# A change to a kernel

A Trainium2 kernel in raw Bass. Each change is traced through the code before it is run; then its result is given, and at the end why.

## The inputs

From the reference program:

~~~python
D_MODEL = 1024
BATCH = 1
SEQ = 2048
DEPTH = 1
DEC_BATCH = 1
DEC_SEQ = 32
PAST_LEN = 1024
CHUNK = 64
MIX_WIDTH = D_MODEL
D_POOL = MIX_WIDTH // 2
POOL_WINDOWS = (2, 4, 8, 16)
POOL_GROUPS = len(POOL_WINDOWS)
POOL_GC = D_POOL // POOL_GROUPS
POOL_HIST = max(POOL_WINDOWS) - 1
D_ATTN = MIX_WIDTH - D_POOL
HEAD_DIM = 64
N_HEADS = D_ATTN // HEAD_DIM
N_KV_HEADS = 2
KV_GROUP = N_HEADS // N_KV_HEADS
N_IDX_HEADS = 8
D_IDX = 32
TOPK_MAX = 256
Q_BLOCK = 128
NUM_BUCKETS = 32
MAX_DISTANCE = 1024
EPS = 1e-6
ATTN_SCALE = HEAD_DIM ** -0.5
INDEX_SCALE = (D_IDX ** -0.5) * (N_IDX_HEADS ** -0.5)
_IN_SIZES = (D_POOL, D_POOL, N_HEADS * HEAD_DIM, N_KV_HEADS * HEAD_DIM, N_KV_HEADS * HEAD_DIM,
             N_IDX_HEADS * D_IDX, D_IDX, N_IDX_HEADS, D_ATTN)
IN_COLS = sum(_IN_SIZES)
_SPLITS = tuple(int(s) for s in np.cumsum(_IN_SIZES)[:-1])
kernel_name = "hybrid_pool_dsa_streaming_step"
_drawn_inputs = setup_inputs
def setup_inputs(seed: int = 0) -> dict:
    key = jax.random.key(seed)
    ks = jax.random.split(key, 16)
    f32 = jnp.float32
    return {
        "x_prompt": jax.random.normal(ks[0], (BATCH, SEQ, D_MODEL), f32),
        "x_sample": jax.random.normal(ks[1], (DEC_BATCH, DEC_SEQ, D_MODEL), f32),
        "cache_k": jax.random.normal(ks[2], (DEPTH, DEC_BATCH, PAST_LEN, N_KV_HEADS, HEAD_DIM), f32),
        "cache_v": jax.random.normal(ks[3], (DEPTH, DEC_BATCH, PAST_LEN, N_KV_HEADS, HEAD_DIM), f32),
        "cache_kidx": jax.random.normal(ks[4], (DEPTH, DEC_BATCH, PAST_LEN, D_IDX), f32),
        "state_pool": jax.random.normal(ks[5], (DEPTH, DEC_BATCH, POOL_HIST, D_POOL), f32),
        "rel_bias": 0.5 * jax.random.normal(ks[6], (NUM_BUCKETS, N_HEADS), f32),
        "g_pre": 1.0 + 0.01 * jax.random.normal(ks[7], (DEPTH, D_MODEL), f32),
        "w_in": jax.random.normal(ks[8], (DEPTH, D_MODEL, IN_COLS), f32) * D_MODEL ** -0.5,
        "w_pool": jax.random.normal(ks[9], (DEPTH, POOL_GROUPS, POOL_GC, POOL_GC), f32) * POOL_GC ** -0.5,
        "pool_scale": 1.0 + 0.01 * jax.random.normal(ks[10], (DEPTH, D_POOL), f32),
        "w_out": jax.random.normal(ks[11], (DEPTH, MIX_WIDTH, D_MODEL), f32) * MIX_WIDTH ** -0.5,
        "g_post": 1.0 + 0.01 * jax.random.normal(ks[12], (DEPTH, D_MODEL), f32),
    }
def setup_inputs(seed=0):
    import zlib
    import numpy as np
    out = dict(_drawn_inputs(seed))
    spreads = {}
    factors = {}
    for name, (base, spread) in spreads.items():
        noise = np.random.default_rng([zlib.crc32(name.encode()), seed]).standard_normal(out[name].shape)
        drawn = base * np.exp(spread * noise) if base else spread * noise
        out[name] = __import__('jax').numpy.asarray(drawn.astype(out[name].dtype))
    for name, factor in factors.items():
        out[name] = (out[name] * factor).astype(out[name].dtype)
    return out
~~~

## The kernel

This version passes the check below. Parts that the changes do not touch are left out, as marked.

~~~python
from contextlib import ExitStack
import numpy as np
import concourse.bass as bass
from concourse import mybir
ALU = mybir.AluOpType
ACT = mybir.ActivationFunctionType
AX = mybir.AxisListType
F32 = mybir.dt.float32
F32R = mybir.dt.float32r
BF16 = mybir.dt.bfloat16
F16 = mybir.dt.float16
I32 = mybir.dt.int32
U32 = mybir.dt.uint32
P = 128
D = 1024
DC = D // P
SEQ, DEC, PAST = 2048, 32, 1024
CHUNK = 64
NPT = SEQ // P
ST = NPT
NT = NPT + 1
TOKENS = NT * P
DPOOL, NG = 512, 4
HIST = 15
UOFF = 16
NH, HD, NKV, GRP = 8, 64, 2, 4
NIH, DI = 8, 32
TOPK = 256
NBUCKETS = 32
EPS = 1e-6
ATTN_SCALE = HD ** -0.5
INDEX_SCALE = (DI ** -0.5) * (NIH ** -0.5)
C_U, C_GA, C_Q, C_K, C_V, C_QI, C_KI, C_WI, C_GB = 0, 512, 1024, 1536, 1664, 1792, 2048, 2080, 2088
COLS = 2600
BASE = {"GB": C_GB, "Q": C_Q, "GA": C_GA, "U": C_U}
FIRST_ORDER = [(kind, g) for g in range(4) for kind in ("GB", "Q", "GA", "U")]
LAST_ORDER = [(kind, g) for g in range(4) for kind in ("U", "GA")] + [(kind, g) for g in range(4) for kind in ("GB", "Q")]
GROUP = DC * P
TMW = C_GB - C_K
BIAS_TILES = 6
BIAS_W = BIAS_TILES * P
GLEN = BIAS_W + P - 1
MASKED = -1e30
KEPT = -1.0
UNSEEN = -2.0
LEAST = -3e38
ZOOM_AT = 16
ALL_ROUNDS = 26
EXPONENT = 0x7F800000
INVERSE = float(254 << 23)
MAGIC = float(0x5F3759DF)
EARLY = range(TOPK // P, 8)
SHARED = range(4, 8)
def search_pieces(t):
    first, n = (ZOOM_AT, 1) if t in SHARED else (0, 4)
    return [(r, min(r + n, ALL_ROUNDS)) for r in range(first, ALL_ROUNDS, n)]
BLOCKS = [(0, 4), (4, 4), (8, 4), (12, 2), (14, 3)]
SHARES = {4: [4, 4, 4, 4], 2: [8, 8], 3: [3, 3, 10]}
def key_tiles(t):
    return t + 1 if t < NPT else PAST // P + 1
def place_of(t):
    return t if t < NPT else PAST // P
def score_chunks(t):
    n = key_tiles(t) * P
    return [(a, min(a + 1024, n)) for a in range(0, n, 1024)]
def phase1_steps():
    steps = [("N", 0), ("WT",), ("N", 1)]
    unscaled = list(FIRST_ORDER)
    def scale(n):
        while unscaled and n:
            steps.append(("WG", *unscaled.pop(0)))
            n -= 1
    inside = {}
    pending = []
    found, sharing, closing, seeking, chosen = [], [], [], [], set()
    def spread(k):
        for _ in range(min(k, len(pending))):
            steps.append(pending.pop(0))
    def project(step, left, rounds=2):
        k = -(-len(pending) // left) if left > 0 else 0
        pieces = [pending.pop(0) for _ in range(min(k, len(pending), 2 * DC if step[0] == "TM" else DC))]
# ... lines 82 to 91 left out
    def seek():
        take_up()
        if seeking:
            steps.append(seeking.pop(0))
            if steps[-1][0] == "SM":
                chosen.add(steps[-1][1])
            take_up()
    def free(t):
        return t - 2 < EARLY[0] or t - 2 in chosen
    def take_up():
        while found and found[0] not in SHARED and free(found[0]):
            t = found.pop(0)
            steps.append(("SL", t))
            seeking.extend([("SP", t, *piece) for piece in search_pieces(t)] + [("SM", t)])
# ... lines 106 to 122 left out
    def pool_part():
        while windows:
            steps.append(("PD", *windows[0]))
            short.append(("PL", *windows.pop(0)))
    def transposes(t):
        short.extend(("TR", t, part) for part in range(3))
    def settle():
        while short:
            steps.append(short.pop(0))
    def scores(t):
        return [("I", t, h, c) for c in range(len(score_chunks(t))) for h in range(NIH)] if t >= TOPK // P else []
    for b, (t0, nt) in enumerate(BLOCKS):
        last = b == len(BLOCKS) - 1
# ... lines 136 to 217 left out
def build(nc, A):
    ctx = ExitStack()
    with ctx:
        keep = {}
        def sb(stack, name, shape, dt):
            return stack.enter_context(nc.sbuf_tensor(name, shape, dt))
        def sem(name):
            return ctx.enter_context(nc.semaphore(name))
        def dram(name, shape, dt=F32):
            return nc.dram_tensor(name, shape, dt, kind="Internal").ap()
# ... lines 228 to 238 left out
        loaded = {name: ctx.enter_context(nc.semaphore(name)) for name in ("eb_in", "v_in", "S_in0")}
# ... lines 240 to 243 left out
        loaded |= {name: ctx.enter_context(nc.semaphore(name)) for name in ("qh_in0", "qh_in1", "ql_in0")}
        unit = sb(ctx, "unit", [P, NT], F32)
        banks = [ctx.enter_context(nc.psum_tensor(f"bank{i}", [P, 512], F32)) for i in range(4)]
        wide = [ctx.enter_context(nc.psum_tensor(f"wide{i}", [P, 1024], F32)) for i in range(2)]
# ... lines 248 to 270 left out
    def __init__(self, sb, st, tiles, keys):
        self.above = sb(st, f"above{keys}", [P, keys], BF16)
        self.reach = sb(st, f"reach{keys}", [P, keys], BF16)
        self.cand, self.cnt, self.side, self.room, self.lo, self.hi = (
            sb(st, f"search{keys}_{i}", [P, tiles], F32) for i in range(6))
class Slot:
    def __init__(self, B, i):
        self.above, self.reach = B.above, B.reach
        self.cand, self.cnt, self.side, self.room, self.lo, self.hi = (
            x[:, i:i + 1] for x in (B.cand, B.cnt, B.side, B.room, B.lo, B.hi))
def half_width(r):
    return 2.0 ** -r
def normalise(dve, done, n, B, scores, units):
    for s, unit in zip(scores, units):
        dve.tensor_scalar(s, s, unit, None, ALU.mult).then_inc(done, 1)
    dve.memset(B.cand[:, 0:len(scores)], 0.0).then_inc(done, 1)
    return n + len(scores) + 1
def recentre(dve, done, n, B, scores):
    m = len(scores)
    dve.wait_ge(done, n)
    for i, s in enumerate(scores):
        dve.tensor_scalar(s, s, B.cand[:, i:i + 1], None, ALU.subtract).then_inc(done, 1)
    dve.wait_ge(done, n + m)
    dve.memset(B.cand[:, 0:m], 0.0).then_inc(done, 1)
    return n + m + 1
def halve(dve, done, n, B, scores, first, last):
    m = len(scores)
    for r in range(first, last):
# ... lines 299 to 314 left out
def choose(dve, done, n, B, i, s, parts=(0, 1, 2)):
    def link(ins):
        nonlocal n
        ins.then_inc(done, 1)
        n += 1
    half = half_width(ALL_ROUNDS - 1)
    col = slice(i, i + 1)
    w = s.shape[1]
    dve.wait_ge(done, n)
    if 0 in parts:
        link(dve.tensor_scalar(B.lo[:, col], B.cand[:, col], half, None, ALU.subtract))
        link(dve.tensor_scalar(B.hi[:, col], B.cand[:, col], half, None, ALU.add))
        dve.wait_ge(done, n)
        link(dve.tensor_scalar(B.above[:, 0:w], s, B.hi[:, col], None, ALU.is_gt, ALU.add, accum_out=B.cnt[:, col]))
        link(dve.tensor_scalar(B.reach[:, 0:w], s, B.lo[:, col], None, ALU.is_ge))
        dve.wait_ge(done, n)
        link(dve.tensor_scalar(B.room[:, col], B.cnt[:, col], -1.0, float(TOPK), ALU.mult, ALU.add))
# ... lines 332 to 340 left out
def homes(home):
    EB = home[:, 0:6 * GROUP].rearrange("p (h n) -> p h n", h=NH)
    S0 = home[:, 6 * GROUP:8 * GROUP]
    wout = home[:, 8 * GROUP:16 * GROUP].rearrange("p (c n) -> p c n", c=DC)
    vx = home[:, 16 * GROUP:16 * GROUP + NPT * 3 * HD].rearrange("p (j a d) -> p j a d", j=NPT, a=3)
    ma = home[:, 16 * GROUP + NPT * 3 * HD:16 * GROUP + NPT * 3 * HD + 2 * NG * P]\
        .rearrange("p (i g n) -> p i g n", i=2, g=NG)
    return EB, S0, wout, vx, ma
def load_q_tile(sp, out, part, t, came):
    both = part[:, t].rearrange("(k d) j n -> d k (j n)", k=NKV)
    for half in range(2):
        sp.dma_start(out[half * HD:(half + 1) * HD].rearrange("p k j n -> p k (j n)"), both).then_inc(came, 16)
def phase1(nc, A, sb, sem, identf, identb, k2, home, loaded, unit, xs, first_q, banks, wide, q_dram, gb_dram, ma_dram,
           s_dram, m_dram, g_dram, k_dram):
    steps, inside = phase1_steps()
    in_projection = {piece for pieces in inside.values() for piece in pieces}
    fa, fg, fd, fi = number(steps)
    norm_order = {s[1]: i for i, s in enumerate(x for x in steps if x[0] == "N")}
    pool_order = {s[1:]: i for i, s in enumerate(x for x in steps if x[0] == "PL")}
    with ExitStack() as st:
        WT = home[:, 16 * GROUP:16 * GROUP + DC * TMW].rearrange("p (c n) -> p c n", c=DC)
        WG = {part: home[:, i * GROUP:(i + 1) * GROUP].rearrange("p (c n) -> p c n", c=DC)
              for i, part in enumerate(LAST_ORDER)}
        EB, S0, wout, vx, ma = homes(home)
        rows_at = -(-nc.sbuf_base // 32) * 32
        sb(st, "rows_home", [P, 2 * DPOOL + 8], F32)
        rows = nc.alloc_sbuf_tensor_at("rows", [HIST, 2, DPOOL], F32, offset=rows_at)
        G = nc.alloc_sbuf_tensor_at("G", [NH, GLEN], F32, offset=rows_at)
# ... lines 369 to 386 left out
        S = sb(st, "S", [P, 2, 1024], F32)
# ... lines 388 to 391 left out
        U = sb(st, "U", [P, NG, UOFF + 512], F32)
        win = sb(st, "win", [P, 2, UOFF + 512], F32)
        B = Search(sb, st, 1, key_tiles(EARLY[-1]) * P)
# ... lines 395 to 442 left out
        g_stores = [s for s in steps if s[0] in ("GB", "PL")]
        g_slot = {s: i for i, s in enumerate(g_stores)}
        q_slot = {s: i for i, s in enumerate(x for x in steps if x[0] == "Q")}
        tm_order = {s[1]: i for i, s in enumerate(x for x in steps if x[0] == "TM")}
        scaled_at = {part: k + 1 for k, part in enumerate(FIRST_ORDER)}
        last_block = len(BLOCKS) - 1
        def width(b):
            return BLOCKS[b][1] * P if b < len(BLOCKS) - 1 else 2 * P + DEC
        def span(b):
            return width(b) if b < len(BLOCKS) - 1 else 2 * P + UOFF + DEC
        def place_in_block(t):
            return P * (t - max(t0 for t0, _ in BLOCKS if t0 <= t))
        def index_keys(t):
            return kiT if t < NPT else kiTs
        chunk_order = {(t, c): i for i, (t, c) in enumerate(
            (t, c) for t in range(TOPK // P, NT) for c in range(len(score_chunks(t))))}
        def chunks_to(t):
            return sum(len(score_chunks(u)) for u in range(TOPK // P, t + 1))
        def stores_of(i, n):
            return 16 * len(range(i, n, 2))
        def loads_of(t):
            return 16 * len(range(EARLY[0] + (t - EARLY[0]) % 2, t + 1, 2))
        def shared_by(t, r, part):
            return (1 + 3 * ZOOM_AT) * (t - SHARED[0]) + 1 + 3 * r + part
        with nc.Block() as block:
            @block.sync
            def _(sp):
                def load_x(i, t):
                    if i >= 3:
                        prev = [u for u in norm_order if norm_order[u] == i - 3][0]
                        sp.wait_ge(fa_full, fa["H", prev, 1] + 1)
                    if t == ST:
                        sp.wait_ge(x_zeroed, 1)
                        sp.dma_start(xs[0:DEC, i % 3, :], A["x_sample"][0]).then_inc(x_in[i % 3], 16)
                    else:
                        sp.dma_start(xs[:, i % 3, :], A["x_prompt"][0, t * P:(t + 1) * P, :]).then_inc(x_in[i % 3], 16)
                order = sorted(norm_order, key=norm_order.get)
                load_x(0, order[0])
                sp.dma_start(gpre[:], A["g_pre"]).then_inc(gpre_in, 16)
# ... lines 482 to 488 left out
                load_x(2, order[2])
                for k, part in enumerate(FIRST_ORDER):
                    if k == 2:
                        load_x(3, order[3])
# ... lines 493 to 506 left out
                def load_ck(j):
                    if j >= 2:
                        sp.wait_ge(ck_split, j - 1)
                    sp.dma_start(ck[:, j % 2, 0:NKV * HD], A["cache_k"][0, 0, j * P:(j + 1) * P].rearrange("t k d -> t (k d)"))\
                      .then_inc(ck_in[j % 2], 16)
                    sp.dma_start(ck[:, j % 2, NKV * HD:], A["cache_kidx"][0, 0, j * P:(j + 1) * P])\
                      .then_inc(ck_in[j % 2], 16)
                load_ck(0)
                load_ck(1)
                def store_keys(j):
                    sp.wait_ge(kst_full, j + 1)
                    sp.dma_start(k_dram[:, :, j * P:(j + 1) * P].rearrange("k p n -> p k n"), kst[:, j % 2])\
                      .then_inc(ks_out[j % 2], 16)
# ... lines 520 to 637 left out
            def _(pool):
# ... lines 639 to 649 left out
                for s in steps:
# ... lines 651 to 655 left out
                    elif s[0] == "PD":
                        b, g = s[1:]
                        w = 2 << g
                        T = span(b)
# ... lines 660 to 669 left out
                        step, level = 1, 0
                        while step < w:
                            a = UOFF - (w - 2 * step)
                            dst = win[:, level % 2, :]
# ... lines 674 to 687 left out
                        fin = src[:, UOFF:UOFF + T]
                        pool.tensor_scalar(fin, fin, 1.0 / w, None, ALU.mult).then_inc(win_chain, 1)
                        chain += 1
                        pool.wait_ge(win_chain, chain)
# ... lines 692 to 703 left out
            def _(act):
                def bias_row():
                    act.wait_ge(g_full, 1)
                    act.wait_ge(nfar_done, 1)
                    act.activation(G[:, 0:512], banks[2][0:NH, :], ACT.Exp, bias=nfar[:]).then_inc(g_exp, 1)
                    act.activation(G[:, 512:GLEN], banks[3][0:NH, 0:GLEN - 512], ACT.Exp, bias=nfar[:])\
                       .then_inc(g_exp, 1)
                def store_parts(j):
                    if j >= 2:
                        act.wait_ge(ks_out[j % 2], 16 * (j // 2))
                    return act.activation(kst[:, j % 2].rearrange("p k n -> p (k n)"), banks[3][:, 0:NKV * P], ACT.Copy)\
                              .then_inc(kst_full, 1)
                def turn(k):
                    if k - 1 in low_parts:
                        act.wait_ge(fa_free, k)
                low_parts = {fa[x] for x in steps if x[0] == "Q"}
                norms = rounds = 0
                for s in steps:
# ... lines 722 to 780 left out
                    elif s[0] == "TM":
                        t = s[1]
                        o = tm_order[t]
                        for part, (a, b) in enumerate(((0, 256), (256, 552))):
                            k = fa["TM", t, part]
                            turn(k)
# ... lines 787 to 801 left out
                    elif s[0] == "U":
# ... lines 803 to 808 left out
                        if b == len(BLOCKS) - 1:
                            act.activation(U[:, g, 2 * UOFF + 2 * P:2 * UOFF + 2 * P + DEC], banks[k % 2][:, 2 * P:T], ACT.Copy)
                            T = 2 * P
                        act.activation(U[:, g, UOFF:UOFF + T], banks[k % 2][:, 0:T], ACT.Copy).then_inc(fa_free, 1)
                    elif s[0] in ("GB", "GA"):
                        k = fg[s]
                        T = width(s[1])
# ... lines 816 to 870 left out
            def _(pe):
                def fa_bank(key):
                    k = fa[key]
                    if k >= 2:
                        pe.wait_ge(fa_free, k - 1)
                    return banks[k % 2]
                def fd_bank(key):
                    k = fd[key]
                    if k >= 1:
                        pe.wait_ge(fd_free, k)
                    else:
                        pe.wait_ge(g_exp, 2)
                    return banks[3]
                def contract(out, stationary, moving, pieces=(), by_row_block=None):
                    for c in range(DC):
                        if by_row_block is not None:
                            pe.wait_ge(by_row_block, c + 1)
                        mm = pe.matmul(out, stationary(c), moving(c), start=(c == 0), stop=(c == DC - 1))
                        if c < DC - 1:
                            for piece in pieces[c * len(pieces) // (DC - 1):(c + 1) * len(pieces) // (DC - 1)]:
                                if piece[0] == "I":
                                    score(*piece)
                                else:
                                    aside(*piece)
                    return mm
                def score(_, t, h, c):
                    k = fi["I", t, h, c]
                    a, b = score_chunks(t)[c]
                    if k >= 2:
                        pe.wait_ge(fi_free, k - 1)
                    pe.wait_ge(fd_free, fd["TR", t, 2] + 1)
                    for x in range(a, b, 512):
                        y = min(x + 512, b)
                        mm = pe.matmul(wide[k % 2][:, x - a:y - a], qiT[:, t % 2, h, :], index_keys(t)[:, x:y],
                                       start=True, stop=True)
                    mm.then_inc(fi_full, 1)
                def aside(*s):
# ... lines 908 to 930 left out
                    elif s[0] == "PL":
                        b, g = s[1:]
                        T = width(b)
# ... lines 934 to 937 left out
                        if b == len(BLOCKS) - 1:
                            pe.matmul(bank[:, 2 * P:T], wpool[:, g, :], fin[:, 2 * P + UOFF:2 * P + UOFF + DEC], start=True,
                                      stop=True)
                            T = 2 * P
# ... lines 942 to 947 left out
                for s in steps:
# ... lines 949 to 959 left out
                    elif s[0] == "TM":
                        t = s[1]
                        tt = place_in_block(t)
                        for part, (a, b) in enumerate(((C_K, C_QI), (C_QI, C_GB))):
                            bank = fa_bank(("TM", t, part))
                            pe.wait_ge(fa_free, last_h + 1)
                            pieces = inside[s][part * len(inside[s]) // 2:(part + 1) * len(inside[s]) // 2]
                            contract(bank[:, 0:b - a], lambda c: hT[:, c, tt:tt + P], lambda c: WT[:, c, a - C_K:b - C_K],
                                     pieces, wt_scaled if t == 0 and part == 0 else None).then_inc(fa_full, 1)
                    elif s[0] in ("Q", "GA", "U", "GB"):
                        b, g = s[1:]
                        T = width(b)
# ... lines 972 to 991 left out
                    elif s[0] == "NP":
                        bank = fd_bank(s)
                        last = UOFF + 2 * P + (UOFF + DEC) * s[1]
                        for g in range(NG):
                            pe.wait_ge(fa_free, fa["U", len(BLOCKS) - 1, g] + 1)
                            tr = pe.transpose(bank[0:HIST, g * P:(g + 1) * P], U[:, g, last - HIST:last], identf[:])
                        tr.then_inc(fd_full, 1)
                    elif s[0] in ("TR", "CK", "PL") and s not in in_projection:
# ... lines 1000 to 1003 left out
            def _(dve):
                n = 0
                splits = 0
                def split_high(parts, src):
                    dve.tensor_copy(parts[:, :, 0, :].bitcast(F32R), src).then_inc(dve_chain, 1)
                def split_low(parts, src):
                    return dve.tensor_tensor(parts[:, :, 1, :], src, parts[:, :, 0, :], ALU.subtract)
                for s in steps:
                    if s[0] == "N":
# ... lines 1013 to 1015 left out
                        n = inverse_root(dve, dve_chain, n, small[:, 0:1], small[:, 1:2], small[:, 2:3],
                                         ss[:, t:t + 1], 1.0 / D)
                        dve.tensor_scalar(xs[:, i % 3, :], xs[:, i % 3, :], small[:, 1:2], None, ALU.mult)\
                           .then_inc(h_ready, 1)
                    elif s[0] == "WT":
                        dve.wait_ge(g_full, 1)
                        dve.tensor_scalar(nfar[:], banks[3][0:NH, GLEN - 513:GLEN - 512], -1.0, None, ALU.mult)\
                           .then_inc(nfar_done, 1)
                        dve.wait_ge(gpre_in, 16)
                        for c in range(DC):
                            dve.wait_ge(wt_in[c], 16)
                            dve.tensor_scalar(WT[:, c, :], WT[:, c, :], gpre[:, c:c + 1], None, ALU.mult)\
                               .then_inc(wt_scaled, 1)
                    elif s[0] == "WG":
# ... lines 1030 to 1034 left out
                        if k == 12:
                            dve.wait_ge(small_in, 48)
                            dve.tensor_scalar(pscale[:], pscale[:], 0.5, None, ALU.mult).then_inc(pscale_set, 1)
                    elif s[0] == "TM":
                        t = s[1]
# ... lines 1040 to 1051 left out
                        if o >= 4:
                            dve.wait_ge(s_ready, chunks_to(t - 2))
                        dve.tensor_scalar(wi[:, o % 2, :], kq[:, o % 2, 544:552], INDEX_SCALE, None, ALU.mult)\
                           .then_inc(split_done, 1)
                        n += 3
# ... lines 1057 to 1085 left out
                    elif s[0] in ("GB", "GA"):
                        k = fg[s]
                        T = width(s[1])
# ... lines 1089 to 1102 left out
                    elif s[0] == "SP":
                        _, t, first, last = s
                        w = key_tiles(t) * P
                        row = Se[t % 2][:, 0:w]
                        if first == 0:
                            dve.wait_ge(Se_in[t % 2], loads_of(t))
                            n = normalise(dve, dve_chain, n, B, [row], [unit[:, t:t + 1]])
                        elif first == ZOOM_AT and t in SHARED:
                            dve.wait_ge(shared, shared_by(t, ZOOM_AT, 0))
                            dve.tensor_scalar(B.cand[:], minus[:, t % 2:t % 2 + 1], -1.0, None, ALU.mult)\
                               .then_inc(minus_taken, 1)
                            dve.wait_ge(minus_taken, t - SHARED[0] + 1)
                        n = halve(dve, dve_chain, n, B, [row], first, last)
                    elif s[0] == "SC":
                        _, t, part = s
# ... lines 1118 to 1128 left out
                    elif s[0] == "I":
# ... lines 1130 to 1138 left out
                        if h == 0:
                            dve.tensor_scalar(row, relu[:, k % 2, 0:b - a], w, None, ALU.mult).then_inc(relu_used, 1)
                            continue
                        dve.wait_ge(relu_used, k)
                        dve.scalar_tensor_tensor(row, relu[:, k % 2, 0:b - a], w, row, ALU.mult, ALU.add)\
                           .then_inc(relu_used, 1)
                        if h < NIH - 1:
                            continue
                        last = c == len(score_chunks(t)) - 1
                        dve.wait_ge(relu_used, k + 1)
                        dve.tensor_reduce(peak[:, c:c + 1], row, AX.X, ALU.max, apply_absolute_value=True).then_inc(dve_chain, 1)
                        n += 1
                        dve.wait_ge(dve_chain, n)
                        if not last:
                            dve.memset(small[:, 0:1], 0.0).then_inc(s_ready, 1)
                            continue
                        if c:
                            dve.tensor_tensor(peak[:, 0:1], peak[:, 0:1], peak[:, 1:2], ALU.max).then_inc(dve_chain, 1)
                            n += 1
                            dve.wait_ge(dve_chain, n)
                        dve.tensor_scalar(unit[:, t:t + 1], peak[:, 0:1], 1e-20, None, ALU.max).then_inc(dve_chain, 1)
                        dve.tensor_scalar(small[:, 3:4], peak[:, 0:1], 1e-20, UNSEEN, ALU.max, ALU.mult)\
                           .then_inc(dve_chain, 1)
                        n += 2
                        dve.wait_ge(dve_chain, n)
                        bits = unit[:, t:t + 1].bitcast(I32)
                        dve.tensor_scalar(bits, bits, EXPONENT, None, ALU.bitwise_and).then_inc(dve_chain, 1)
                        n += 1
                        dve.wait_ge(dve_chain, n)
# ... lines 1168 to 1172 left out
def phase2(nc, A, sb, sem, identf, identb, k2, home, loaded, unit, xs, first_q, banks, wide, q_dram, gb_dram, ma_dram,
           s_dram, m_dram, g_dram, k_dram):
    def chunks(t):
        n = key_tiles(t) * P
        return [(a, min(a + 512, n)) for a in range(0, n, 512)]
    def near(t, kt):
        return place_of(t) - kt < BIAS_TILES
    fx, fl, near_count = {}, {}, {}
    n_near = 0
    for t in range(NT):
        for h in range(NH):
            for c in range(len(chunks(t))):
                fx[t, h, c] = len(fx)
        fx[t, "X"] = len(fx)
        for kv in range(NKV):
            for kt in range(key_tiles(t)):
                fl[t, kv, kt] = len(fl)
                n_near += near(t, kt)
                near_count[t, kv, kt] = n_near
    def queries(t):
        return P if t < NPT else DEC
    def jobs(t):
        return [(t, kv, kt) for kv in range(NKV) for kt in range(key_tiles(t))] if 0 <= t < NT else []
    def last_fl(t, kv=NKV - 1):
        return fl[t, kv, key_tiles(t) - 1]
    def last_fx(t):
        return fx[t, NH - 1, len(chunks(t)) - 1]
    def sized(t):
        return [("X", t)] if 0 <= t < NT else []
    max_banks = [banks[0][:], banks[1][:], wide[1][:, 512:1024]]
    def maxima_of(t):
        return [(t, h, c) for h in range(NH) for c in range(len(chunks(t)))] if 0 <= t < NT else []
    NSK = PAST // P + 1
    FIRST = EARLY[-1] + 1
    HALVED = 1 + 3 * ZOOM_AT
    def searched(t):
        return FIRST <= t < NT
    def sslot(t):
        return (t - FIRST) % 3
    def spread(items, first, last):
        return [(first + (last - first) * i / max(len(items), 1), i, x) for i, x in enumerate(items)]
    def in_step(t, *series):
        placed = [(at - t, s, i, x) for s, items in enumerate(series) for at, i, x in items if t <= at < t + 1]
        return [x for *_, x in sorted(placed, key=lambda e: e[:3])]
    def in_order(*series):
        return in_step(0, *(spread(*x) for x in series))
    ACT_SPAN = {FIRST: (0.0, 1.6), FIRST + 1: (1.6, 3.3), FIRST + 2: (3.3, 5.0)}
    DVE_SPAN = {FIRST: (1.7, 3.2), FIRST + 1: (3.4, 4.6), FIRST + 2: (5.0, 5.85)}
    def act_rounds(u):
        pieces = [("N", u)]
        for r in range(ZOOM_AT):
            pieces += [("K", u, r), ("T", u, r)]
        return spread(pieces, *ACT_SPAN.get(u, (u - 4.8, u - 3.8)))
    def dve_rounds(u):
        return spread([("R", u, r) for r in range(ZOOM_AT, ALL_ROUNDS)], *DVE_SPAN.get(u, (u - 3.75, u - 2.15)))\
            + [(u - 2.1, 0, ("C", u)), (u - 1.95, 0, ("W", u))]
    def pe_step(t):
        before = t - 2 if 0 <= t - 2 < NT else None
        outs = [("O", before, i, c) for i in range(2) for c in range(DC)]
        outs = outs if before is not None else []
        return in_order(([("A", *j) for j in jobs(t)], 0.0, 1.0),
                        ([("M", *m) for m in maxima_of(t + 1)], 0.08, 0.78), (sized(t + 1), 0.82, 0.82),
                        (outs[:8], 0.04, 0.46), (outs[8:], 0.54, 0.98))
    def dve_step(t):
        series = [dve_rounds(u) for u in range(FIRST, NT)]
        series += [spread([("M", *m) for m in maxima_of(t + 1)], t + 0.08, t + 0.78)]
        if 0 <= t - 1 < NT:
            series.append([(t + 0.2, 0, ("I", t - 1))])
        if 0 <= t - 3 < NT:
            series.append([(t + 0.5, 0, ("P", t - 3))])
        if 0 <= t + 1 < NT:
            series.append([(t + 0.79, 0, ("L", t + 1)), (t + 0.86, 1, ("S", t + 1))])
        return in_step(t, *series)
    def act_step(t):
        series = [spread([("E", *j) for j in jobs(t)], t, t + 1)] + [act_rounds(u) for u in range(FIRST, NT)]
        if 0 <= t - 2 < NT:
            series.append([(t + 0.5, 0, ("Y", t - 2, 0)), (t + 0.999, 1, ("Y", t - 2, 1))])
        return in_step(t, *series)
    with ExitStack() as st:
        EB, S0, wout, vx, ma = homes(home)
        vxs = sb(st, "vxs", [P, NSK, 3, HD], F32)
        k2s = [sb(st, f"k2s{kv}", [P, NSK * P], F32R) for kv in range(NKV)]
        gpost = sb(st, "gpost", [P, D], F32)
        S1 = sb(st, "S2", [P, 2, SEQ], F32)
        S = [S0, S1[:, 0, :], S1[:, 1, :]]
        B = Search(sb, st, 3, SEQ)
        slots = [Slot(B, i) for i in range(3)]
        spare = sb(st, "spare", [P, 1], F32)
        mask = sb(st, "mask", [P, 3, SEQ], BF16)
        act_junk = sb(st, "act_junk", [P, SEQ], BF16)
        act_sum, act_side = (sb(st, f"act_search{i}", [P, 1], F32) for i in range(2))
        minus_cand = sb(st, "minus_cand", [P, 2], F32)
        enough = sb(st, "enough", [P, NT], F32)
        junk = sb(st, "max_junk", [P, 2, 512], BF16)
        qh = [first_q[0], first_q[1], sb(st, "qh2", [P, NKV, GRP, P], F32R)]
        ql = [first_q[2], sb(st, "ql1", [P, NKV, GRP, P], F32R)]
        gb = sb(st, "gb", [P, 2, 512], F32)
        xr = sb(st, "xr", [P, D], F32)
        E = sb(st, "E", [P, 4, GRP, P], F32)
        shift = sb(st, "shift", [P, 2, NH, P], BF16)
        osum = sb(st, "osum", [P, 2, 512], F32)
        den = sb(st, "den", [P, 2, 512], F32)
        yT = sb(st, "yT", [P, 2, 4, P], F32)
        sq = sb(st, "sq", [P, 512], BF16)
        mxp = sb(st, "mxp", [P, NH, 4], F32)
        nmax = sb(st, "nmax", [P, NH], F32)
        least = sb(st, "least", [P, 1], F32)
        base = sb(st, "base", [P, 2], F32)
        ss2 = sb(st, "ss2", [P, NT, 2], F32)
        root = sb(st, "root", [P, 4], F32)
        osb = sb(st, "osb", [P, 2, D], F32)
        eb_in, v_in = loaded["eb_in"], loaded["v_in"]
        wout_in = sem("wout_in")
        qh_in = [loaded["qh_in0"], loaded["qh_in1"], sem("qh_in2")]
        ql_in = [loaded["ql_in0"], sem("ql_in1")]
        gpost_in = sem("gpost_in")
        vx_set = sem("vx_set")
        S_in = [loaded["S_in0"], sem("S_in1"), sem("S_in2")]
        S_used = sem("S_used")
        mask_in = [sem(f"mask_in{i}") for i in range(3)]
# ... lines 1293 to 1312 left out
        with nc.Block() as block:
            @block.sync
            def _(sp):
                def load_S(t):
                    if not searched(t):
                        return
                    if t >= FIRST + 3:
                        sp.wait_ge(S_used, t - FIRST - 2)
                    n = key_tiles(t) * P
                    sp.dma_start(S[sslot(t)][:, 0:n], s_dram[t, :, 0:n]).then_inc(S_in[sslot(t)], 16)
                def load_mask(t):
                    if t in EARLY:
                        if t >= 3:
                            sp.wait_ge(fl_full, last_fl(t - 3) + 1)
                        n = key_tiles(t) * P
                        sp.dma_start(mask[:, t % 3, 0:n], m_dram[t, :, 0:n]).then_inc(mask_in[t % 3], 16)
                def load_high(t):
                    if t < NT:
                        if t >= 3:
                            sp.wait_ge(fl_full, last_fl(t - 3) + 1)
                        load_q_tile(sp, qh[t % 3][:].bitcast(F32), q_dram[0], t, qh_in[t % 3])
                def load_low(t):
                    if t < NT:
                        if t >= 2:
                            sp.wait_ge(fl_full, last_fl(t - 2) + 1)
                        load_q_tile(sp, ql[t % 2][:].bitcast(F32), q_dram[1], t, ql_in[t % 2])
                load_mask(2)
                load_high(2)
                def load_out_weights(i):
                    sp.dma_start(home[:, (8 + 4 * i) * GROUP:(12 + 4 * i) * GROUP],
                                 A["w_out"][:, 4 * i * GROUP:4 * (i + 1) * GROUP]).then_inc(wout_in, 16)
                for t in range(NT + 3):
# ... lines 1345 to 1359 left out
                    if t == 1:
                        load_S(FIRST + 1)
                        load_S(FIRST + 2)
                        load_out_weights(1)
                        sp.dma_start(gpost[:], A["g_post"].broadcast_to([P, D])).then_inc(gpost_in, 16)
                    if t + 5 >= FIRST + 3:
                        load_S(t + 5)
                    if t >= 3:
# ... lines 1368 to 1392 left out
            def _(pool):
                def mean(t):
                    pool.wait_ge(recip_done, t + 1)
                    n = queries(t)
                    means = osum[:, t % 2, 0:GRP * n]
                    pool.tensor_tensor(means, means, den[:, t % 2, 0:GRP * n], ALU.mult)\
                        .then_inc(mean_done, 1)
                    pool.wait_ge(gb_in[t % 2], 16 * (t // 2 + 1))
                    if t >= 2:
                        pool.wait_ge(o_full, 2 * (t - 1))
                    pool.wait_ge(mean_done, t + 1)
                    pool.tensor_tensor(yT[:, t % 2, :, 0:n], means.rearrange("p (j n) -> p j n", j=GRP),
                                       gb[:, t % 2].rearrange("p (j n) -> p j n", j=GRP)[:, :, 0:n], ALU.mult).then_inc(yT_done, 1)
                def residual(t):
                    r = P if t < NPT else DEC
                    pool.wait_ge(xr_in, 16 * (t + 1))
                    pool.wait_ge(post_done, t + 1)
                    pool.tensor_tensor(osb[0:r, t % 2, :], osb[0:r, t % 2, :], xr[0:r, :], ALU.add)\
                        .then_inc(res_done, 1)
# ... lines 1412 to 1416 left out
                pool.memset(vx[:, :, 1, :], 2.0).then_inc(vx_set, 1)
                for t in range(FIRST, NT):
                    pool.memset(enough[:, t:t + 1], key_tiles(t) * P - 2.0 * TOPK + 1.5).then_inc(enough_set, 1)
                pool.memset(vxs[:], 2.0).then_inc(vx_set, 1)
                pool.wait_ge(eb_in, 16)
                for t in range(NT + 3):
                    todo = jobs(t)
                    for i in range(len(todo) + 1):
                        if i == len(todo) // 3 and 0 <= t - 1 < NT:
# ... lines 1426 to 1439 left out
            def _(act):
                def take_sums(t, kv):
                    act.wait_ge(pv_step, last_fl(t, kv) + 1)
                    if t >= 2:
                        act.wait_ge(yT_done, t - 1)
                    own = slice(kv * HD, (kv + 1) * HD)
                    other = slice((1 - kv) * HD, (2 - kv) * HD)
                    n = GRP * queries(t)
                    act.activation(osum[own, t % 2, 0:n], wide[0][own, kv * 512:kv * 512 + n], ACT.Copy)\
                       .then_inc(sums_out, 1)
                    act.activation(den[own, t % 2, 0:n], wide[0][other, kv * 512:kv * 512 + n], ACT.Copy)\
                       .then_inc(sums_out, 1)
                load_q_tile(act, ql[1][:].bitcast(F32), q_dram[1], 1, ql_in[1])
                def halved_by(t, r, part):
                    return HALVED * (t - FIRST) + 1 + 3 * r + part
                act.wait_ge(enough_set, NT - FIRST)
                waiting = []
                for t in range(NT + 2):
                    for kind, *at in act_step(t):
                        if kind == "N":
                            u = at[0]
                            s = S[sslot(u)][:, 0:key_tiles(u) * P]
                            act.wait_ge(S_in[sslot(u)], 16 * ((u - FIRST) // 3 + 1))
                            act.activation(s, s, ACT.Copy, scale=unit[:, u:u + 1]).then_inc(halved, 1)
                        elif kind == "K":
# ... lines 1465 to 1474 left out
                        elif kind == "T":
                            u, r = at
                            if r == 0 and u >= FIRST + 2:
                                act.wait_ge(cand_taken, u - FIRST - 1)
                            act.wait_ge(halved, halved_by(u, r, 1))
                            act.activation(act_side[:], act_sum[:], ACT.Sign, bias=enough[:, u:u + 1])\
# ... lines 1481 to 1498 left out
                        else:
# ... lines 1500 to 1505 left out
                            act.activation(E[:, k % 4, :, 0:n],
                                           banks[2 + k % 2][:, 0:GRP * n].rearrange("p (j n) -> p j n", j=GRP), ACT.Exp,
                                           bias=base[:, t % 2:t % 2 + 1]).then_inc(fl_free, 1)
                            while waiting and last_fl(*waiting[0]) <= k - 2:
                                take_sums(*waiting.pop(0))
                            if kt == key_tiles(t) - 1:
                                waiting.append((t, kv))
                    if t == ST:
                        while waiting:
                            take_sums(*waiting.pop(0))
            @block.tensor
            def _(pe):
# ... lines 1518 to 1530 left out
                def spread_least(t):
                    k = fx[t, "X"]
                    pe.wait_ge(least_done, t + 1)
                    pe.wait_ge(fx_free, k - 2)
                    pe.matmul(max_banks[k % 3][:, 0:P], least[:].broadcast_to([P, P]), identf[:], start=True, stop=True)\
                      .then_inc(fx_full, 1)
# ... lines 1537 to 1581 left out
                for t in range(-1, NT + 2):
# ... lines 1583 to 1585 left out
                    for kind, *at in pe_step(t):
# ... lines 1587 to 1592 left out
                        else:
                            logits(*at)
                            behind.append(at)
                            if len(behind) > 2:
                                weighted_values(*behind.pop(0))
            @block.vector
            def _(dve):
                n = 0
                def link(ins):
                    nonlocal n
                    ins.then_inc(dk, 1)
                    n += 1
                def continue_search(u):
                    nonlocal n
                    dve.wait_ge(halved, HALVED * (u - FIRST + 1))
                    dve.tensor_scalar(slots[sslot(u)].cand, minus_cand[:, u % 2:u % 2 + 1], -1.0, None, ALU.mult)\
                       .then_inc(cand_taken, 1)
                    dve.wait_ge(cand_taken, u - FIRST + 1)
                def choose_keys(u):
                    nonlocal n
                    w = key_tiles(u) * P
                    if u > FIRST:
                        dve.wait_ge(mask_done, u - FIRST)
                    n = choose(dve, dk, n, slots[sslot(u)], 0, S[sslot(u)][:, 0:w])
                    dve.memset(spare[:], 0.0).then_inc(S_used, 1)
                def set_mask(u):
                    w = key_tiles(u) * P
                    dve.wait_ge(fl_full, last_fl(u - 3) + 1)
                    dve.tensor_scalar(mask[:, u % 3, 0:w], B.reach[:, 0:w], MASKED, KEPT, ALU.mult, ALU.add)\
                       .then_inc(mask_done, 1)
                def maximum(t, h, c):
                    if h == 0 and c == 0:
# ... lines 1625 to 1628 left out
                        else:
                            dve.wait_ge(mask_done, t - FIRST + 1)
                    k = fx[t, h, c]
                    a, b = chunks(t)[c]
# ... lines 1633 to 1637 left out
                def find_least(t):
                    dve.wait_ge(fx_free, last_fx(t) + 1)
                    if t >= 1:
                        dve.wait_ge(shift_done, t)
                    link(dve.tensor_reduce(nmax[:], mxp[:, :, 0:len(chunks(t))], AX.X, ALU.max, negate=True))
                    dve.wait_ge(dk, n)
                    dve.tensor_reduce(least[:], nmax[:], AX.X, ALU.max).then_inc(least_done, 1)
                def set_shift(t):
# ... lines 1646 to 1650 left out
                    dve.wait_ge(fx_free, fx[t, "X"] + 1)
                    link(dve.tensor_scalar(lift, lift, 0.0, None, ALU.max))
                    dve.wait_ge(dk, n)
                    link(dve.tensor_scalar(nmax[:], nmax[:], lift, KEPT, ALU.subtract, ALU.add))
# ... lines 1655 to 1657 left out
                def invert_sums(t):
                    dve.wait_ge(sums_out, 4 * (t + 1))
                    n = GRP * queries(t)
                    dve.reciprocal(den[:, t % 2, 0:n], den[:, t % 2, 0:n]).then_inc(recip_done, 1)
                def post_norm(t):
                    nonlocal n
                    dve.wait_ge(o_free, 4 * (t + 1))
                    link(dve.tensor_tensor(root[:, 3:4], ss2[:, t, 0:1], ss2[:, t, 1:2], ALU.add))
                    dve.wait_ge(dk, n)
                    n = inverse_root(dve, dk, n, root[:, 0:1], root[:, 1:2], root[:, 2:3], root[:, 3:4], 1.0 / D)
                    dve.wait_ge(gpost_in, 16)
                    dve.scalar_tensor_tensor(osb[:, t % 2], osb[:, t % 2], root[:, 1:2], gpost[:], ALU.mult, ALU.mult)\
                       .then_inc(post_done, 1)
                for t in range(-1, NT + 3):
                    for kind, *at in dve_step(t):
                        if kind == "R":
                            u, r = at
                            if r == ZOOM_AT:
                                continue_search(u)
                            n = halve(dve, dk, n, slots[sslot(u)], [S[sslot(u)][:, 0:key_tiles(u) * P]], r, r + 1)
# ... lines 1678 to 1691 left out
INPUTS = ["x_prompt", "x_sample", "cache_k", "cache_v", "cache_kidx", "state_pool", "rel_bias", "g_pre", "w_in",
          "w_pool", "pool_scale", "w_out", "g_post"]
OUTPUTS = {
# ... lines 1695 to 1700 left out
def tables():
# ... lines 1702 to 1708 left out
    assert bucket[-1] == half - 1 and n[-1] >= 558
    onehot = (bucket[None, :] == np.arange(NBUCKETS)[:, None]).astype(np.float32)
    fix = np.ones((P, NG, 16), np.float32)
    for g in range(NG):
# ... lines 1713 to 1720 left out
    def ordered(columns):
        return columns.reshape(1, D, NKV, GRP, HD).transpose(0, 1, 3, 2, 4).reshape(1, D, NH * HD)
    def by_partition(rows):
        return rows.reshape(DC, P, -1).transpose(1, 0, 2).reshape(P, -1)
# ... lines 1725 to 1732 left out
def program(nc, arrays):
    A = {n: nc.dram_tensor(n, a.shape, mybir.dt.from_np(a.dtype), kind="ExternalInput").ap() for n, a in arrays.items()}
    for n, shape in OUTPUTS.items():
        A[n] = nc.dram_tensor(n, shape, F32, kind="ExternalOutput").ap()
    build(nc, A)
def kernel(**inputs):
    import concourse.bacc as bacc
    from concourse.bass_utils import run_bass_kernel_spmd
    nc = bacc.Bacc("TRN2", target_bir_lowering=False, num_devices=1, dynamic_dma_scratch_size=1024)
    arrays = layout(inputs)
    program(nc, arrays)
    r = run_bass_kernel_spmd(nc, [arrays], core_ids=[0])
    return tuple(r.results[0][n] for n in OUTPUTS)
~~~

## The check

Each version is built for the chip and then run in the instruction-level simulator with its race detector on. The run must end, and the outputs must be finite and agree with the reference within bounds. A version can fail by a data race, a semaphore race, a deadlock, NaN or inf, wrong values, a read of memory that it has not written, or a refusal by the build. The simulator fills memory that was never written with NaN and refuses most reads of bytes that still belong to an earlier tile. The race detector takes semaphore waits and drains, with what follows from them, as order. Queue order serves between TensorE's matmuls and transposes, except in the row-tile case below; on another engine it does not order a compute instruction's write after an earlier compute instruction's read, whatever the distance. It also counts as data races, when nothing orders them, two engines on one PSUM bank and 32-partition quadrant, reads included; two matmuls from different row tiles of one tiling mode into one bank and quadrant; and two Pool instructions in which different Q7 cores both read or both write the same 16 partitions, the cores being counted from each operand's start partition. A wait on an engine's compute instruction covers its earlier compute instructions. Most reads of SBUF or PSUM bytes last written under another tensor's name are refused, padding included.

## Change 1, to the kernel above

~~~diff
--- before.py
+++ after.py
@@ -1216,16 +1216,34 @@
         return [x for *_, x in sorted(placed, key=lambda e: e[:3])]
     def in_order(*series):
         return in_step(0, *(spread(*x) for x in series))
-    ACT_SPAN = {FIRST: (0.0, 1.6), FIRST + 1: (1.6, 3.3), FIRST + 2: (3.3, 5.0)}
-    DVE_SPAN = {FIRST: (1.7, 3.2), FIRST + 1: (3.4, 4.6), FIRST + 2: (5.0, 5.85)}
-    def act_rounds(u):
+    def work(t):
+        return 2 * len(jobs(t)) + 0.4 * len(maxima_of(t + 1)) + 16
+    def evenly(items, first, last):
+        total = sum(work(t) for t in range(first, last))
+        placed = []
+        for i, x in enumerate(items):
+            t, left = first, total * i / len(items)
+            while left >= work(t):
+                left -= work(t)
+                t += 1
+            placed.append((t + left / work(t), i, x))
+        return placed
+    def act_pieces(u):
         pieces = [("N", u)]
         for r in range(ZOOM_AT):
             pieces += [("K", u, r), ("T", u, r)]
-        return spread(pieces, *ACT_SPAN.get(u, (u - 4.8, u - 3.8)))
-    def dve_rounds(u):
-        return spread([("R", u, r) for r in range(ZOOM_AT, ALL_ROUNDS)], *DVE_SPAN.get(u, (u - 3.75, u - 2.15)))\
-            + [(u - 2.1, 0, ("C", u)), (u - 1.95, 0, ("W", u))]
+        return pieces
+    def dve_pieces(u):
+        return [("R", u, r) for r in range(ZOOM_AT, ALL_ROUNDS)]
+    def act_rounds():
+        return evenly([x for u in range(FIRST, FIRST + 3) for x in act_pieces(u)], 0, FIRST - 2)\
+            + [x for u in range(FIRST + 3, NT) for x in spread(act_pieces(u), u - 4.8, u - 3.8)]
+    def dve_rounds():
+        early = [x for u in range(FIRST, FIRST + 3) for x in dve_pieces(u)]
+        lead = 2 * len(early) // 5
+        return evenly([None] * lead + early, 0, FIRST - 2)[lead:]\
+            + [x for u in range(FIRST + 3, NT) for x in spread(dve_pieces(u), u - 3.75, u - 2.15)]\
+            + [x for u in range(FIRST, NT) for x in ((u - 2.1, 0, ("C", u)), (u - 1.95, 0, ("W", u)))]
     def pe_step(t):
         before = t - 2 if 0 <= t - 2 < NT else None
         outs = [("O", before, i, c) for i in range(2) for c in range(DC)]
@@ -1234,7 +1252,7 @@
                         ([("M", *m) for m in maxima_of(t + 1)], 0.08, 0.78), (sized(t + 1), 0.82, 0.82),
                         (outs[:8], 0.04, 0.46), (outs[8:], 0.54, 0.98))
     def dve_step(t):
-        series = [dve_rounds(u) for u in range(FIRST, NT)]
+        series = [dve_rounds()]
         series += [spread([("M", *m) for m in maxima_of(t + 1)], t + 0.08, t + 0.78)]
         if 0 <= t - 1 < NT:
             series.append([(t + 0.2, 0, ("I", t - 1))])
@@ -1244,7 +1262,7 @@
             series.append([(t + 0.79, 0, ("L", t + 1)), (t + 0.86, 1, ("S", t + 1))])
         return in_step(t, *series)
     def act_step(t):
-        series = [spread([("E", *j) for j in jobs(t)], t, t + 1)] + [act_rounds(u) for u in range(FIRST, NT)]
+        series = [spread([("E", *j) for j in jobs(t)], t, t + 1)] + [act_rounds()]
         if 0 <= t - 2 < NT:
             series.append([(t + 0.5, 0, ("Y", t - 2, 0)), (t + 0.999, 1, ("Y", t - 2, 1))])
         return in_step(t, *series)
~~~

### Trace

1. The diff, in order.
 - `ACT_SPAN` and `DVE_SPAN` go. `work(t)` and `evenly(items, first, last)` place items by weighted work over steps first..last-1.
 - `act_pieces(u)` and `dve_pieces(u)` list the same N/K/T and R pieces as before.
 - `act_rounds()` places all 99 ACT pieces of u = 8, 9, 10 over steps 0..5. Later u keep their old spans.
 - `dve_rounds()` places 30 R pieces of u = 8, 9, 10 behind 12 dummies over steps 0..5. C and W keep u-2.1 and u-1.95.
 - `dve_step` and `act_step` each take one series instead of one per u. No tile, bank, shape or increment changes. What changes is the position of instructions that use `halved`, `cand_taken`, `S_in`, `minus_cand` and the S slots.

2. Constants. `EARLY` is range(2, 8), so FIRST = 8, FIRST - 2 = 6, and u = 8, 9, 10 map to `sslot` 0, 1, 2. `jobs(t)` has 2(t+1) entries, and `maxima_of(t+1)` has 8·ceil((t+2)/4).
 work(0) = 4 + 3.2 + 16 = 23.2; work(1) = 27.2; work(2) = 31.2; work(3) = 16 + 6.4 + 16 = 38.4; work(4) = 42.4; work(5) = 46.4.
 The starts of steps 0..6 are 0, 23.2, 50.4, 81.6, 120.0, 162.4, 208.8.

3. Does `evenly` run off its range? The last ACT item has i = 98: 208.8·98/99 = 206.69, inside step 5 at 5.954. The last DVE item has i = 41: 203.83, at 5.893. No division by zero, and t stays at most 5. C of u = 10 is at 7.9, after its rounds; C of u = 8 is at 5.9.
 Its R pieces end far earlier. Sort keys `e[:3]` are (position, series, i). Within one series, equal positions could only arise between unlike items, and the key still orders them. Nothing here breaks.

4. ACT positions. One piece is 208.8/99 = 2.109 units.
 - u = 8, pieces 0..32: the last T is at 67.49, position 2 + 17.09/31.2 = 2.548.
 - u = 9, pieces 33..65: the last K (64) is at 134.98, position 4.353; the last T (65) is at 137.09, position 4 + 17.09/42.4 = 4.403.
 - u = 10, pieces 66..98: the last T is at 5.954.

5. DVE positions. The list is 42 long, 4.971 units each, and `[lead:]` drops the first 12.
 - u = 8 starts at i = 12: 59.66, position 2.297.
 - u = 9 starts at i = 22: 109.37, position 3 + 27.77/38.4 = 3.723.
 - u = 10 starts at i = 32: 159.09, position 4.922.
 In each case DVE reaches the first R before ACT's queue position for the last T. The removed tables had 1.7 against 1.6, 3.4 against 3.3, and 5.0 against 5.0.

6. What does the first R wait for? `if r == ZOOM_AT: continue_search(u)`, and that begins `dve.wait_ge(halved, HALVED * (u - FIRST + 1))` with HALVED = 49. `halved_by` counts 1 for N plus 3 per round over 16 rounds, so 49 is the full count of ACT's search for u = 8 and 98 for u = 9. The K body is partly left out, but 98 cannot be met before the round-15 pieces of u = 9. DVE therefore stands still until ACT reaches those pieces. The question is whether ACT can reach them with DVE stopped.

7. u = 8: DVE stops at 2.297. Maxima of tile 3 are 8 pieces at 2.08 + 0.0875·i, so DVE has done 0, 1 and 2 (2.255). There are three `max_banks`, so PE can issue M0..M5, the last at 2.5175; M6 is at 2.605. ACT before 2.548 needs E jobs of t = 2 at 2.0, 2.167, 2.333 and 2.5. The matching A job at 2.5 on PE precedes M5. `Y` for tile 0 part 0 at 2.5 needs the first 8 O pieces, all before 0.46, and their yT(0) follows I(0) at 1.2 on DVE, already issued. The shift of tile 2 was set at 1.86. ACT gets to 2.548, and `halved` reaches 49. This overlap costs time only.

8. u = 9: DVE stops at 3.723, waiting for 98. Its step-3 pieces after that are M15 of tile 4 (0.08 + 0.04375·15 = 0.736), `L` for tile 4 at 3.79 and `S` for tile 4 at 3.86. Neither `find_least(4)` nor `set_shift(4)` has been issued.

9. PE in step 3: `sized(t + 1)` places X for tile 4 at 0.82. `spread_least(4)` does `pe.wait_ge(least_done, t + 1)`, which is 5. The increment is `dve.tensor_reduce(least[:], nmax[:], AX.X, ALU.max).then_inc(least_done, 1)` in `find_least`, one per tile; tiles 0..3 give 4. The fifth belongs to `L` for tile 4, behind the blocked DVE wait. PE stops at 3.82, before A job 7 of tile 3 (0.875) and before every job of tile 4.

10. ACT: can it still reach 4.353? E jobs of tile 3 sit at 3 + i/8, so job 7 is at 3.875 and reads a logits bank that PE has not filled. The wait in that E branch lies in left-out lines, so a printed wait is preferable. `fl` runs 0..1, 2..5, 6..11, 12..19 for tiles 0..3, so `last_fl(3, 1)` = 19. At E job k = 21 (tile 4 index 1, position 4.1) the loop `last_fl(*waiting[0]) <= k - 2` pops (3, 1), and `take_sums` does `act.wait_ge(pv_step, last_fl(t, kv) + 1)` = 20. PE issues the weighted values of job 19 only after `logits` of job 21, as `len(behind) > 2` needs three queued. That is behind X at 3.82. Position 4.1 precedes 4.353, so ACT stops before round 15 of u = 9.

11. The cycle: DVE waits for `halved` 98 from ACT at about 4.4; ACT waits for PE work issued after 3.82; PE waits for `least_done` 5 from DVE at 3.79. Each engine takes its own stream in order and a semaphore wait holds what follows, so nothing breaks it. Sync and Pool increment neither `halved` nor `least_done` in the printed lines.

12. Remaining places. u = 10 has the same shape: DVE stops at 4.922 for 147, while ACT's last T is at 5.954 and lies behind E jobs of tile 5. `S` for tile 5 at 4.86 is already issued, but L for tile 6 at 5.79 is not, and X for tile 6 at 5.82 stops PE before A jobs that ACT needs by 5.954. This one would come later. For slot reuse, `load_S(11)` still waits for `S_used` 1, and T of u = 10 waits `cand_taken` 1, given at 2.297; neither adds a race.

13. Weighing. No new unordered access appears, as each moved piece carries its own waits and the search pieces keep their order among themselves. The moved wait for u = 9 closes a three-engine cycle that does not depend on timing, and the first such stop (u = 8) gets through. The forecast is a deadlock in phase 2 around steps 3 and 4.

Verdict before the run: it deadlocks (chance of passing: 4 in 100).

### Result

The version deadlocked.

~~~text
DeadlockException: Deadlock detected!
simulate(): machine quiescent with 11 timeline(s) still parked — deadlock:
  Core 0: PE waits for DVE, DVE waits for ACT, ACT waits for PE.
  Core 0: PE is stuck at I-10666 (EventSemaphore, just before kernel.py:1553): least_done (Sem218) is 4 and must be >= 5. DVE I-13672 (TensorReduce, kernel.py:1662) would add 1, but comes 12 instructions after I-13653, where DVE is stuck; 12 more instructions would add to it.
  Core 0: DVE is stuck at I-13653 (TensorScalarPtr, kernel.py:1626): halved (Sem212) is 81 and must be >= 98. ACT I-8601 (Activation, kernel.py:1498) would add 1, but comes 2 instructions after I-8598, where ACT is stuck; 359 more instructions would add to it.
  Core 0: ACT is stuck at I-8598 (EventSemaphore, just before kernel.py:1524): fl_full (Sem220) is 19 and must be >= 20. PE I-10672 (Matmult, kernel.py:1568) would add 1, but comes 5 instructions after I-10666, where PE is stuck; 270 more instructions would add to it.
  Core 0: SP is stuck at I-7629 (DMACopy, kernel.py:1346): fl_
~~~

## Trying a fix

Step 11's cycle: DVE needs `halved` 98 and stands at 81, PE needs `least_done` 5, and ACT needs `fl_full` 20, at step 10's tile-3 job 7. Step 12's u = 10 has the same slip; both need ACT's search placed before `continue_search`.

~~~diff
--- before.py
+++ after.py
@@ -1237,9 +1237,9 @@
         return [("R", u, r) for r in range(ZOOM_AT, ALL_ROUNDS)]
     def act_rounds():
-        return evenly([x for u in range(FIRST, FIRST + 3) for x in act_pieces(u)], 0, FIRST - 2)\
+        return evenly([x for u in range(FIRST, FIRST + 3) for x in act_pieces(u)], 0, FIRST - 3)\
             + [x for u in range(FIRST + 3, NT) for x in spread(act_pieces(u), u - 4.8, u - 3.8)]
     def dve_rounds():
         early = [x for u in range(FIRST, FIRST + 3) for x in dve_pieces(u)]
-        lead = 2 * len(early) // 5
+        lead = len(early) // 2 - 1
         return evenly([None] * lead + early, 0, FIRST - 2)[lead:]\
             + [x for u in range(FIRST + 3, NT) for x in spread(dve_pieces(u), u - 3.75, u - 2.15)]\
~~~

ACT's 99 pieces over 162.4 units end the three searches at 52.5, 106.6 and 160.8. With `lead` 14, DVE starts them at 66.4, 113.9 and 161.3, each later. The last R falls near 5.898, just before C of u = 8 at 5.9. ACT's `N` for u = 9 and 10 stays later than in the passing kernel. The narrow margins are fixed by arithmetic; left-out SP and K lines are the remaining risk. Chance of passing: 91 in 100.

The patched version passed the check.

The run confirms that the cycle is gone with both hunks together; neither was run alone, and the patched version was not run on a chip. It cures the fault: each search's increments now come before DVE's wait, which is kept. By position, the `FIRST - 3` hunk alone would leave u = 10 at 159.1 against 160.8. No E job lies between those two positions, so that slip might get through as u = 8's did: placing ACT's whole search before `continue_search` is enough, but "both need" is stricter than the rule. The patch gives up step 5 of the schedule for ACT's early pieces. No other printed place needs mending.

## Why change 1 failed

The deciding rule comes from the code and the message: each stream runs in order, so a wait must not precede work that its own increments need. Before the change, `DVE_SPAN` protected these lines by starting DVE's part of each of these searches no earlier than the end of its `ACT_SPAN`.

A chip would hang too: the Trainium skill's page on debugging hangs names unsatisfiable semaphore waits as a cause.

The trace in hindsight. The forecast was right, and by the real cause: steps 8 to 11 decided it.

Step 10 left the E branch's wait open because its lines are left out, and used `take_sums` at 4.1 instead. The message settles it: ACT stops earlier, at the E job at 3.875.

Step 8's list of DVE's step-3 pieces leaves out two more R pieces of u = 9, at 3.853 and 3.982; its conclusion about `find_least(4)` and `set_shift(4)` holds.

Step 12 is false in "X for tile 6 at 5.82 stops PE": DVE, stopped at 4.922, takes no maxima of tile 6, so by step 7's three-bank reasoning PE would stop at the fourth, M3, at about 5.21. That rests on left-out lines of the PE block and was not run. The early start at u = 10 is real; in the patched version DVE reaches that wait after ACT's last T, at about 4.975 against 4.961.

To carry over. When a change moves work within in-order engine streams that wait on each other, compare the position of each wait with that of the last increment it needs. If the wait comes first, check whether anything queued behind it feeds, directly or through other engines, the work that the increment needs.
